# A change to a kernel

A Trainium2 kernel in raw Bass. Each change is traced through the code before it is run; then its result is given, and at the end why.

## The inputs

From the reference program:

~~~python
D_MODEL = 1024
BATCH = 1
SEQ = 1024
DEPTH = 2
DEC_BATCH = 8
DEC_SEQ = 8
PAST_LEN = 8192
PAGE_SIZE = 128
N_EVEN = (DEPTH + 1) // 2
N_ODD = DEPTH // 2
HEAD_DIM = 64
SB_HEADS = 8
SB_WIDTH = SB_HEADS * HEAD_DIM
SB_BLOCK = 128
SSM_WIDTH = D_MODEL // 2
SSM_GROUP = 16
SSM_GROUPS = SSM_WIDTH // SSM_GROUP
SSM_STATE = 64
DIL_PATTERNS = ((128, 1), (512, 4), (2048, 16))
DIL_HEADS = 4
DIL_WIDTH = DIL_HEADS * HEAD_DIM
DIL_BLOCK = 128
ML_HEADS = 4
ML_HEAD_DIM = 128
ML_WIDTH = ML_HEADS * ML_HEAD_DIM
ML_CHUNK = 64
D_FF = 4 * D_MODEL
ROPE_THETA = 10000.0
LN_EPS = 1e-5
DN_ALPHA = (2 * DEPTH) ** 0.25
DN_BETA = (8 * DEPTH) ** -0.25
EVEN_IN = 3 * SB_WIDTH + SSM_WIDTH
EVEN_OUT = SB_WIDTH + SSM_WIDTH
ODD_IN = 3 * len(DIL_PATTERNS) * DIL_WIDTH + 4 * ML_WIDTH + 2 * ML_HEADS
ODD_OUT = DIL_WIDTH + ML_WIDTH
kernel_name = "hybrid_sb_s5_dilated_mlstm_step"
~~~

The reference program's inputs, by name, type and shape:

~~~text
x_prompt: float32 [1, 1024, 1024]
x_sample: float32 [8, 8, 1024]
cache_sb_kv: float32 [1, 640, 128, 2, 8, 64]
state_ssm: float32 [1, 8, 2, 32, 64]
cache_dil0_kv: float32 [1, 8, 128, 2, 4, 64]
cache_dil1_kv: float32 [1, 8, 512, 2, 4, 64]
cache_dil2_kv: float32 [1, 8, 2048, 2, 4, 64]
state_mlstm_c: float32 [1, 8, 4, 128, 128]
state_mlstm_n: float32 [1, 8, 4, 128]
state_mlstm_m: float32 [1, 8, 4]
page_table: int32 [8, 64]
w_in_even: float32 [1, 1024, 2048]
w_out_even: float32 [1, 1024, 1024]
sb_bias: float32 [1, 8]
ssm_lambda_re: float32 [1, 32, 64]
ssm_lambda_im: float32 [1, 32, 64]
ssm_log_dt: float32 [1, 32]
ssm_b_re: float32 [1, 32, 64, 16]
ssm_b_im: float32 [1, 32, 64, 16]
ssm_c_re: float32 [1, 32, 16, 64]
ssm_c_im: float32 [1, 32, 16, 64]
ssm_d: float32 [1, 32, 16]
ssm_w_glu: float32 [1, 512, 512]
w_in_odd: float32 [1, 1024, 4360]
w_out_odd: float32 [1, 768, 1024]
mlstm_b_if: float32 [1, 2, 4]
ln_mix_g: float32 [2, 1024]
ln_mix_b: float32 [2, 1024]
ln_ffn_g: float32 [2, 1024]
ln_ffn_b: float32 [2, 1024]
ffn_w1: float32 [2, 1024, 4096]
ffn_w2: float32 [2, 4096, 1024]
~~~

## The kernel

This version passes the check below. Parts that the changes do not touch are left out, as marked.

~~~python
from contextlib import ExitStack
import numpy as np
import concourse.bass as bass
import concourse.mybir as mybir
F32 = mybir.dt.float32
I32 = mybir.dt.int32
F32R = mybir.dt.float32r
ALU = mybir.AluOpType
ACT = mybir.ActivationFunctionType
AX = mybir.AxisListType
P = 128
SEQ = 1024
DB, DS = 8, 8
# ... lines 14 to 16 left out
KD = D // P
TT = 9
# ... lines 19 to 23 left out
SBH, HD = 8, 64
# ... lines 25 to 33 left out
        self.nc, self.io, self.ctx = nc, io, ctx
# ... lines 35 to 47 left out
    def sem(self, name):
        self.sems.append(self.nc.alloc_semaphore(name))
        return self.sems[-1]
    def late_sem(self, name, value):
        sem = self.nc.alloc_semaphore(name)
# ... lines 53 to 58 left out
class HighWeights:
    def __init__(self, raw_at, first, second):
        self.raw_at, self.pieces = raw_at, (first, second)
# ... lines 62 to 64 left out
class Ahead:
    def __init__(self, K, name, shape, source, side="right", at=None):
        self.K, self.source, self.ctx = K, source, ExitStack()
        if at is None:
# ... lines 69 to 79 left out
def load_exp_and_ln(nc):
    nc.scalar.add_instruction(mybir.InstLoadActFuncSet(name=nc.get_next_instruction_name(), act_func_set_id=EXP_AND_LN,
                                                       engine=mybir.EngineType.Activation, ins=[], outs=[]))
class Chain:
    def __init__(self, eng, sem, base=0):
        self.eng, self.sem, self.n, self.base = eng, sem, 0, base
# ... lines 86 to 93 left out
def turn_and_project(K, T, xH, xL, qT_at, uT_at, I, space):
    nc, io = K.nc, K.io
    w_in = io["w_in_even"][0].rearrange("(k p) n -> p k n", p=P)
    RING, PIECES, NB = 4, 4, 6
    PK = KD // PIECES
    with ExitStack() as ctx:
        sb = lambda name, shape, dt=F32: ctx.enter_context(nc.sbuf_tensor("pe_" + name, shape, dt))
        at = lambda name, offset, dt: nc.alloc_sbuf_tensor_at("pe_" + name, [P, KD, HALF], dt, offset=offset)
# ... lines 102 to 108 left out
        raw, wL, wH = ([at(f"{n}{i}", places[i], dt) for i in range(4)] for n, places, dt in (("raw", raw_at, F32), ("wl", raw_at, F32R), ("wh", high_at, F32R)))
# ... lines 110 to 143 left out
        def high_tile(a, t):
            r = rows_of(t)
            for h in range(2):
                a.wait_ge(turned, 2 * t + h + 1)
                a.activation(xH[:, 4 * h:4 * h + 4, t * P:t * P + r], turn_b[h][:, :, 0:r], ACT.Copy).then_inc(x_high, 1)
        def low_tile(v, t):
            r = rows_of(t)
            for h in range(2):
                f, cols = slice(4 * h, 4 * h + 4), slice(t * P, t * P + r)
                v.wait_ge(x_high, 2 * t + h + 1)
                v.tensor_tensor(xL[:, f, cols], turn_b[h][:, :, 0:r], xH[:, f, cols].bitcast(F32), ALU.subtract).then_inc(x_low, 1)
        def copy(eng, which, run, split_tile, split_weights):
# ... lines 156 to 159 left out
            for i, u in enumerate(units):
# ... lines 161 to 168 left out
                if kind == "T" and SLABS[s][1] is T["uT"]:
# ... lines 170 to 180 left out
        with nc.Block() as block:
            @block.sync
            def _(sp):
# ... lines 184 to 187 left out
                def load_w(s):
                    if OWNER[s] is not None:
                        sp.wait_ge(done, last[OWNER[s]])
                    sp.dma_start(raw[HOME[s]][:, :, :], w_in[:, :, SLABS[s][0]:SLABS[s][0] + HALF]).then_inc(w_loaded[HOME[s]], 16)
# ... lines 192 to 240 left out
            def _(a):
                copy(a, 0, lambda o, i: a.activation(o, i, ACT.Copy).then_inc(copied[0], 1), high_tile, high_weights)
            @block.vector
            def _(v):
# ... lines 245 to 247 left out
                copy(v, 1, lambda o, i: v.tensor_copy(o, i).then_inc(copied[1], 1), low_tile, low_weights)
# ... lines 249 to 299 left out
        self.K = K
        sb = lambda name, shape, dt=F32: ctx.enter_context(K.nc.sbuf_tensor("si_" + name, shape, dt, side="right"))
# ... lines 302 to 316 left out
        io = self.K.io
        sp.dma_start(self.table[:, :], io["page_table"].rearrange("b n -> (b n)").rearrange("(a n) -> a n", a=1)).then_inc(self.table_loaded, 16)
        for c, b, at, src in row_blocks():
# ... lines 320 to 324 left out
        for c, b, at, src in row_blocks():
# ... lines 326 to 351 left out
def stick_both(K, T, I, factors):
    nc, io = K.nc, K.io
    blocks = prompt_blocks()
    NB, NU, CH = len(blocks), 2 * len(blocks), PIECE * P
    with ExitStack() as ctx:
        sb = lambda name, shape, dt=F32: ctx.enter_context(nc.sbuf_tensor("ss_" + name, shape, dt))
        newacc = sb("newacc", [P, 4, P])
        places = [next_left(nc)]
        sb("kv0", [P, 4, 2 * HW])
        places.append(next_left(nc))
        sb("kv1a", [P, 2, 2 * HW])
        kT = sb("kT", [P, 4, 2, 2, PAIRS, 2])
        places.append(next_left(nc))
        sb("kv1b", [P, 2, 2 * HW])
        assert tuple(places) == I.kv_at
# ... lines 367 to 385 left out
        to = ctx.enter_context(nc.psum_tensor("ss_to", [P, 512], F32))
# ... lines 387 to 400 left out
        first = lambda k: blocks[k][3] == blocks[k][1] + 1
        tick = lambda g: g + AHEAD
        copier = lambda u: int(first(u // 2))
        copies = lambda which, u: sum(copier(n) == which for n in range(u + 1))
        with nc.Block() as block:
# ... lines 406 to 555 left out
            def _(v):
# ... lines 557 to 585 left out
                def prompt_left(u):
                    n, i = width(u), u % 3
                    v.wait_ge(p_left, u + 1)
                    own = pl[:, i, CH - n:CH][:, ::-1]
                    if first(u // 2):
                        v.tensor_tensor_scan(own, own, hidden[:, CH - n:CH][:, ::-1], 1.0, ALU.mult, ALU.max).then_inc(p_summed, 1)
                    else:
                        v.wait_ge(p_carried, u - 1)
                        v.tensor_tensor_scan(own, own, none[:, 0:1].to_broadcast([P, n]), pl[:, i, CH:CH + 1],
# ... lines 595 to 601 left out
                def prompt_keep(k):
# ... lines 603 to 605 left out
                    if first(k):
# ... lines 607 to 650 left out
                for g in range(NSTEP + 1):
# ... lines 652 to 677 left out
                    if g == PAD_STEP:
                        assert next(space, "over") == "over"
# ... lines 680 to 689 left out
                assert next(pads, "over") == "over"
# ... lines 691 to 693 left out
            def _(p):
                def prompt_weigh(u):
# ... lines 696 to 701 left out
                    own = pz[:, u % 2, 0:n]
                    p.tensor_tensor(own, own, pl[:, u % 3, CH - n + 1:CH + 1], ALU.mult).then_inc(p_weights, 1)
# ... lines 704 to 719 left out
                assert next(zeros, "over") == "over"
# ... lines 721 to 795 left out
SG, SC, SS = 32, 16, 64
SJ = SG * SS // P
# ... lines 798 to 806 left out
NC = NCH + DB
# ... lines 808 to 811 left out
        self.K = K
        sb = lambda name, shape: ctx.enter_context(K.nc.sbuf_tensor("s5i_" + name, shape, F32, side="right"))
# ... lines 814 to 818 left out
        io, ld = self.K.io, self.loaded
        flat = lambda n: io[n][0].rearrange("g p -> (g p)").rearrange("(j p) -> p j", p=P)
        with self.K.nc.allow_non_contiguous_dma(reason="small"):
# ... lines 822 to 829 left out
class SpaceFactors:
    def __init__(self, K, I, ctx):
        self.K, self.I = K, I
        sb = lambda name, shape: ctx.enter_context(K.nc.sbuf_tensor("s5f_" + name, shape, F32, side="right"))
# ... lines 834 to 836 left out
        self.dt_set, self.lrdt_set, self.mag_set, self.red_set, self.trig_set, self.own = (
            K.sem("s5f_" + n) for n in ("dt", "lrdt", "mag", "red", "trig", "own"))
# ... lines 839 to 845 left out
        io = self.K.io
        with self.K.nc.allow_non_contiguous_dma(reason="small"):
# ... lines 848 to 861 left out
    def pads(self, v, T):
# ... lines 863 to 865 left out
        for q in range(4):
# ... lines 867 to 869 left out
            for r, (x, y, op) in enumerate(((0, 1, ALU.subtract), (1, 0, ALU.add))):
# ... lines 871 to 875 left out
                for a in range(2):
                    lo, own = SS * a, SC * a
                    step(v.tensor_tensor(self.pad(T, r, q)[lo:lo + SS, :, :, own:own + SC], wa[lo:lo + SS], wb[lo:lo + SS], op))
# ... lines 879 to 895 left out
    def vector(self, v):
        (dt, lrdt, mag, m8, den, rden, am1, t0, t1, t2, gr, gi, th, n_, red, ab, sn, cs_) = self.parts()
        lr, li, own = self.I.lam[:, 0, :], self.I.lam[:, 1, :], self.own
# ... lines 899 to 901 left out
        step = Chain(v, own)
        tt = lambda o, x, y, op: step(v.tensor_tensor(o, x, y, op))
        ts = lambda o, x, s1, s2, o1, o2=None: step(v.tensor_scalar(o, x, s1, s2, o1, o2) if o2 is not None else v.tensor_scalar(o, x, s1, None, o1))
        def beside(ins):
            ins.then_inc(own, 1)
# ... lines 907 to 960 left out
        while m < LC:
# ... lines 962 to 966 left out
            v.wait_ge(own, step.n)
# ... lines 968 to 990 left out
def state_space(K, T, I, F):
    nc, io = K.nc, K.io
    uT = T["uT"]
    K.sems.extend([I.loaded, F.c_loaded, F.h0_loaded])
    with ExitStack() as ctx:
        sb = lambda name, shape, dt=F32: ctx.enter_context(nc.sbuf_tensor("s5_" + name, shape, dt))
# ... lines 997 to 1011 left out
        outs = work[0:2 * DB, 0, 0:SJ * P].rearrange("p (j s) -> p j s", j=SJ)
# ... lines 1013 to 1018 left out
        G = [g.rearrange("p (r n) -> p r n", r=2) for g in (work[:, 0, 0:2 * QUARTER * NCH],
                                                            cpad[:, :, :, :].rearrange("p r j c -> p (r j c)"))]
# ... lines 1021 to 1023 left out
        S = {n: K.sem("s5_" + n) for n in ("padz", "kz", "caz", "own",
# ... lines 1025 to 1028 left out
        with nc.Block() as block:
            @block.sync
            def _(sp):
# ... lines 1032 to 1036 left out
                sp.dma_start(io["ssm_sample"][0].rearrange("b r g p -> (b r) (g p)").rearrange("q (j s) -> q j s", j=SJ), outs).then_inc(S["sto"], 16)
# ... lines 1038 to 1049 left out
            def _(a):
# ... lines 1051 to 1084 left out
                for q in range(4):
                    a.wait_ge(S["fturn"], 2 + q)
                    a.activation(outs[:, 4 * q:4 * q + 4, :], banks[3 if q % 2 else 7][0:2 * DB, :].rearrange("p (j s) -> p j s", j=4), ACT.Copy).then_inc(S["osem"], 1)
            @block.vector
            def _(v):
                own = S["own"]
                step = Chain(v, own)
                tt = lambda o, x, y, op: step(v.tensor_tensor(o, x, y, op))
                ts = lambda o, x, s1, s2, o1, o2=None: step(v.tensor_scalar(o, x, s1, s2, o1, o2) if o2 is not None else v.tensor_scalar(o, x, s1, None, o1))
                def beside(ins):
                    ins.then_inc(own, 1)
                    step.n += 1
                def output_weights():
# ... lines 1098 to 1102 left out
                    for r, op in enumerate((ALU.add, ALU.subtract)):
# ... lines 1104 to 1107 left out
                        v.wait_ge(own, step.n)
# ... lines 1109 to 1111 left out
                def forward(q):
# ... lines 1113 to 1121 left out
                    v.wait_ge(own, step.n)
                    beside(v.tensor_tensor(gr_, pa, pb, ALU.add))
                    beside(v.tensor_tensor(quarter(gi_), xi, er, ALU.mult))
                    v.wait_ge(own, step.n)
                    beside(v.tensor_tensor(quarter(pa), xr, ei, ALU.mult))
                    v.wait_ge(own, step.n)
# ... lines 1128 to 1133 left out
                    v.wait_ge(own, step.n)
# ... lines 1135 to 1268 left out
def gate_and_project(K, T, ahead):
    nc, io = K.nc, K.io
    GATES = [(0, 1), (1, 2), (3, 3), (6, 2)]
    NG = len(GATES)
    with ExitStack() as ctx:
        sb = lambda name, shape: ctx.enter_context(nc.sbuf_tensor("gp_" + name, shape, F32))
# ... lines 1275 to 1280 left out
        places = lambda x, s: x[:, tokens(s)].rearrange("p (t k) -> p t k", k=NC)
        with nc.Block() as block:
# ... lines 1283 to 1287 left out
            def _(v):
# ... lines 1289 to 1296 left out
                def close(s):
                    for f in range(4):
                        v.wait_ge(gates, 4 * s + f + 1)
                        out = K.xT[:, 4 + f, :].rearrange("p (k t) -> p t k", t=LC)[:, GATES[s][0]:GATES[s][0] + GATES[s][1], :]
                        v.tensor_tensor(out, places(y[:, f, :], s), places(sq[:, f, :], s), ALU.mult).then_inc(fin, 1)
# ... lines 1302 to 1332 left out
def project_and_norm(K, tag, weights, kt, residual, gain, bias, high_part, low, ahead, given=None, high_w=None):
    nc, io = K.nc, K.io
    LAG = 2
    with ExitStack() as ctx:
        sb = lambda name, shape: ctx.enter_context(nc.sbuf_tensor(f"{tag}_{name}", shape, F32))
# ... lines 1338 to 1344 left out
        x_high, x_split, w_high, w_split = (K.sem(f"{tag}_{n}") for n in ("xh", "xs", "wh", "ws"))
# ... lines 1346 to 1349 left out
        with nc.Block() as block:
# ... lines 1351 to 1367 left out
            def _(pe):
                def project(t):
                    r = rows_of(t)
                    for c in range(2):
# ... lines 1372 to 1377 left out
                        for k in range(kt):
                            if high_w is None:
                                mm = pe.matmul(out_b[u % 4][0:r, :], K.xT[:, k, ts], w[:, k, cs], start=(k == 0), stop=(k == kt - 1))
                                continue
                            if t == 0:
                                pe.wait_ge(w_split, c * kt + k + 1)
# ... lines 1384 to 1398 left out
                if high_w is None:
# ... lines 1400 to 1418 left out
            def _(v):
# ... lines 1420 to 1457 left out
                def low_tile(t):
                    ts = slice(t * P, t * P + rows_of(t))
                    v.wait_ge(x_high, t + 1)
                    v.tensor_tensor(high_part[:, 0:kt, ts], K.xT[:, 0:kt, ts], low[:, 0:kt, ts].bitcast(F32), ALU.subtract).then_inc(x_split, 1)
                def low_weights(c):
                    for k in range(kt):
                        cs = slice(c * 512, (c + 1) * 512)
                        v.wait_ge(w_high, c * kt + k + 1)
                        v.tensor_tensor(low_w[:, k, cs], w[:, k, cs], high_w.part(k)[:, cs].bitcast(F32), ALU.subtract).then_inc(w_split, 1)
                if high_w:
                    low_tile(0)
                    low_weights(0)
                    low_weights(1)
                    low_tile(1)
                for t in range(TT + LAG):
                    if high_w and t + 2 < TT:
                        low_tile(t + 2)
# ... lines 1475 to 1491 left out
            def _(a):
                def high_tile(t):
                    ts = slice(t * P, t * P + rows_of(t))
                    a.activation(low[:, 0:kt, ts], K.xT[:, 0:kt, ts], ACT.Copy).then_inc(x_high, 1)
                if high_w:
                    high_tile(0)
# ... lines 1498 to 1501 left out
                    high_tile(1)
                for t in range(TT + LAG):
                    if high_w and t + 2 < TT:
                        high_tile(t + 2)
# ... lines 1506 to 1533 left out
def feed_forward(K, tag, layer, xH, xL, first_w1, gain, bias, rows, behind=None):
    nc, io = K.nc, K.io
# ... lines 1536 to 1540 left out
    with ExitStack() as ctx:
        sb = lambda name, shape, dt=F32: ctx.enter_context(nc.sbuf_tensor(f"{tag}_{name}", shape, dt))
        raw, loaded = first_w1.w, first_w1.ready
        turn = behind is not None
# ... lines 1545 to 1548 left out
        w2_at = next_left(nc)
# ... lines 1550 to 1574 left out
        if turn:
            behind.settle({"w1h": w1h1_at, "w1l": w1l1_at, "w2": w2_at, "h": h_at, "hh": hh_at},
# ... lines 1577 to 1593 left out
        first = lambda i, c: isinstance(i, int) and i == 0 and c == 0
        final = lambda i, c: isinstance(i, int) and 2 * i + c == NFC - 1
        with nc.Block() as block:
            @block.sync
            def _(sp):
# ... lines 1599 to 1603 left out
                def body(i, c):
                    if not first(i, c):
                        sp.wait_ge(w1_split, count(i, c, 1, 1))
                        load_w2(i, c - 1)
                    if not first(i, c) and not final(i, c):
# ... lines 1609 to 1635 left out
            def _(pe):
# ... lines 1637 to 1641 left out
                def go_up(i, c):
                    s = c % 2
                    pe.wait_ge(w1_split, count(i, c, 1, 1))
                    for u in range(UP):
                        if first(i, c) and u < EARLY_UNITS:
# ... lines 1647 to 1705 left out
                def body(i, c):
                    go_up(i, c)
                    if not first(i, c) and not final(i, c):
# ... lines 1709 to 1722 left out
            def _(a):
# ... lines 1724 to 1734 left out
                def body(i, c):
                    if not first(i, c):
                        high_w2(i, c - 1, count(i, c, 32, 16))
                    for u in range(UP + 1):
                        if u < UP:
                            nn = THIRDS[u // KF][1]
                            if first(i, c) and u < EARLY_UNITS:
                                a.wait_ge(first_w1.early, u + 1)
                            a.wait_ge(up, count(i, c, UP, u + 1))
                            if not (first(i, c) and u < HSLOTS):
                                a.wait_ge(h_split, count(i, c, UP, u + 1 - HSLOTS))
                            a.activation(h[:, u % HSLOTS, 0:nn], up_b[(c * UP + u) % 4][:, 0:nn], ACT.Relu).then_inc(relu, 1)
                        if u >= 1:
                            f, (n0, nn) = (u - 1) % KF, THIRDS[(u - 1) // KF]
                            a.wait_ge(squared, count(i, c, UP, u))
                            if u == 1 and not first(i, c):
                                a.wait_ge(down, count(i, c - 1, DOWN))
                            a.activation(hh[:, c % 2, f, n0:n0 + nn], h[:, (u - 1) % HSLOTS, 0:nn], ACT.Copy).then_inc(h_high, 1)
                        if u == 1 and first(i, c):
# ... lines 1754 to 1756 left out
                    if not first(i, c) and not final(i, c):
# ... lines 1758 to 1771 left out
                for t in range(TT + LAG):
                    if turn and t == TT - 1:
                        a.wait_ge(down, (PAIR + 1) * DOWN)
                        a.wait_ge(turn_kept, 4)
                        behind.high_tile(a, 1)
                    if turn and t == TT + 1:
                        behind.high_tile(a, 2)
# ... lines 1779 to 1785 left out
                    if turn and t >= LAG:
                        keep_turned(t - LAG)
                        if t == LAG:
                            a.wait_ge(turn_kept, 2)
                            behind.high_tile(a, 0)
# ... lines 1791 to 1818 left out
            def _(v):
# ... lines 1820 to 1840 left out
                def body(i, c):
                    if not first(i, c):
                        low_w(w2_high, w2l, w2h, w2_split, i, c - 1)
                    for u in range(UP):
# ... lines 1845 to 1847 left out
                        if u == 1 and first(i, c):
# ... lines 1849 to 1851 left out
                    if first(i, c):
                        scale_rows()
                    if first(i, c) or final(i, c):
# ... lines 1855 to 1858 left out
                def last(i, c):
                    for t in range(TT + 1):
# ... lines 1861 to 1865 left out
                        if turn and t == TT - 1:
                            behind.low_tile(v, 1)
# ... lines 1868 to 1871 left out
                        if turn and t == 3:
                            behind.low_tile(v, 0)
# ... lines 1874 to 1877 left out
                    if turn:
# ... lines 1879 to 1881 left out
                        behind.low_tile(v, 2)
# ... lines 1883 to 1915 left out
WINDOWS = ((128, 1), (512, 4), (2048, 16))
DILH = 4
DW = DILH * HD
# ... lines 1919 to 1925 left out
    r, at = t * P // (SEQ // step), t * P % (SEQ // step)
    return slice(at * step + r, (at + P - 1) * step + r + 1, step)
class Split:
    def __init__(self, K, G, g, weights, wh, wl, xh, xl, first_xh, first_xl):
        at = lambda name, shape, offset: K.nc.alloc_sbuf_tensor_at(f"db{g}_{name}", shape, F32R, offset=offset)
        self.K, self.g, self.weights = K, g, weights
        self.wh, self.wl = at("wh", [P, KD, 2 * DW], wh), at("wl", [P, KD, 2 * DW], wl)
        self.xh, self.xl = ([at(f"{n}{i}", [P, KD, P], places[i]) for i in range(2)] for n, places in (("xh", xh), ("xl", xl)))
        self.first_xh, self.first_xl = at("xhf", [P, KD, P], first_xh), at("xlf", [P, KD, P], first_xl)
        self.x_high, self.x_split = (K.nc.alloc_semaphore(f"db{g}_{n}") for n in ("xh", "xs"))
    def count_pieces(self):
        self.w_high, self.w_split = (self.K.sem(f"db{self.g}_{n}") for n in ("wh", "ws"))
    def given(self, t):
        return self.K.xT[:, :, SEQ:NT] if t == TT - 1 else self.K.xT[:, :, tile_tokens(self.g, t)]
    def high(self, t):
        return self.xh[t % 2] if t else self.first_xh
    def low(self, t):
        return self.xl[t % 2] if t else self.first_xl
    def high_tile(self, a, t):
        r = rows_of(t)
        a.activation(self.high(t)[:, :, 0:r], self.given(t), ACT.Copy).then_inc(self.x_high, 1)
    def low_tile(self, v, t):
        r = rows_of(t)
        v.wait_ge(self.x_high, t + 1)
        v.tensor_tensor(self.low(t)[:, :, 0:r], self.given(t), self.high(t)[:, :, 0:r].bitcast(F32), ALU.subtract).then_inc(self.x_split, 1)
    def high_piece(self, a, k):
        a.wait_ge(self.weights.ready, 16)
        a.activation(self.wh[:, k, :], self.weights.w[:, k, :], ACT.Copy).then_inc(self.w_high, 1)
    def low_piece(self, v, k):
        v.wait_ge(self.w_high, k + 1)
        v.tensor_tensor(self.wl[:, k, :], self.weights.w[:, k, :], self.wh[:, k, :].bitcast(F32), ALU.subtract).then_inc(self.w_split, 1)
    def close(self):
        self.K.sems.extend([self.x_high, self.x_split])
class FirstGroup:
    def __init__(self, K, G, weights, ahead, second):
        self.K, self.G, self.weights, self.ahead, self.second = K, G, weights, ahead, second
        self.w_in = group_columns(K.io, 0)
        out_p, out_s = (K.io["dil0_prompt"][0, 0].rearrange("t c h d -> t c (h d)"),
                        K.io["dil0_sample"][0].rearrange("b s c h d -> (b s) c (h d)"))
        first = SEQ - WINDOWS[0][0]
        self.stores = {}
        for t in range(TT - 1):
            s = tile_tokens(0, t)
            if s.start >= first:
                self.stores[t] = (slice(0, P), out_p[s.start - first:s.stop - first:s.step])
# ... lines 1971 to 1976 left out
    def settle(self, places, qk_b, v_b, t_b, rows_stored):
        self.rows_stored = rows_stored
        K, G, nc = self.K, self.G, self.K.nc
        at = lambda name, shape, offset, dt=F32: nc.alloc_sbuf_tensor_at("dp_" + name, shape, dt, offset=offset)
        self.qk_b, self.v_b = qk_b, v_b
        self.t_b = [b[:, :].rearrange("p (c n) -> p c n", n=P) for b in t_b]
        tile = 4 * KD * P
        raw = G["dead_at"]
        self.w, self.wl, self.wh = self.weights.w, at("wl", [P, KD, 2 * DW], raw, F32R), at("wh", [P, KD, 2 * DW], raw + 4 * tile, F32R)
        self.xh = [at(f"xh{i}", [P, KD, P], offset, F32R) for i, offset in enumerate((raw + 8 * tile, places["w2"]))]
# ... lines 1987 to 1992 stand in the diff
        assert places["w1l"] == G["vd0_at"]
        (self.rope_ld, self.v_loaded, self.x_high, self.x_split, self.w_high, self.w_split, self.v_high, self.v_split,
         self.qk_done, self.v_done, self.products, self.rotated, self.v_copied, self.turned, self.copied, self.v_stored, self.q_kept) = (
            K.sem("dp_" + n) for n in ("ld", "vl", "xh", "xs", "wh", "ws", "vh", "vs2", "qk", "v", "ab", "rot", "vc", "trn", "cp", "vs", "qkp"))
        self.k_stored = [K.sem("dp_ks0"), K.sem("dp_ks1")]
    def given(self, t):
        return self.K.xT[:, :, SEQ:NT] if t == TT - 1 else self.K.xT[:, :, tile_tokens(0, t)]
    def load(self, sp):
        self.weights.start(sp)
        sp.dma_start(self.wv[:, :, :], self.w_in[:, :, 2 * DW:3 * DW]).then_inc(self.v_loaded, 16)
        sp.dma_start(self.rope[:, :, :, :], self.K.io["c_rope"][0]).then_inc(self.rope_ld, 16)
# ... lines 2004 to 2009 stand in the diff
            sp.wait_ge(self.v_copied, t + 1)
            sp.dma_start(dst[:, 1, :], G["vd"][0][part, t, :] if t < TT - 1 else G["vds"][0][:, :]).then_inc(self.v_stored, 16)
    def keys_stored(self, eng):
        for i in range(2):
            eng.wait_ge(self.k_stored[i], self.k_total[i])
    def all_stored(self, eng):
# ... lines 2016 to 2020 left out
    def project_qk(self, pe, t):
        r, xh, xl = rows_of(t), self.xh[t % 2], self.xl[t % 2]
        pe.wait_ge(self.x_split, t + 1)
        if t == 0:
            pe.wait_ge(self.w_split, KD)
# ... lines 2026 to 2032 left out
    def project_v(self, pe, t):
# ... lines 2034 to 2042 left out
        mm.then_inc(self.v_done, 1)
# ... lines 2044 to 2056 left out
    def low_pieces(self, v, ks):
        for k in ks:
            v.wait_ge(self.w_high, k + 1)
            v.tensor_tensor(self.wl[:, k, :], self.w[:, k, :], self.wh[:, k, :].bitcast(F32), ALU.subtract).then_inc(self.w_split, 1)
    def high_values(self, v):
        v.wait_ge(self.v_loaded, 16)
        v.tensor_copy(self.wvh[:, :, :], self.wv[:, :, :]).then_inc(self.v_high, 1)
    def low_values(self, v):
        v.wait_ge(self.v_high, 1)
        v.tensor_tensor(self.wvl[:, :, :], self.wv[:, :, :], self.wvh[:, :, :].bitcast(F32), ALU.subtract).then_inc(self.v_split, 1)
    def low_tile(self, v, t):
        r = rows_of(t)
        v.wait_ge(self.x_high, t + 1)
        v.tensor_tensor(self.xl[t % 2][:, :, 0:r], self.given(t), self.xh[t % 2][:, :, 0:r].bitcast(F32), ALU.subtract).then_inc(self.x_split, 1)
    def rope_products(self, v, t):
# ... lines 2072 to 2078 left out
        for n, dst in ((0, self.a), (1, self.b)):
            ins = v.tensor_tensor(dst[0:r, t % 2, :].rearrange("p (h x) -> p h x", x=HD // 2), halves,
                                  self.rope[0:r, t, n, :].unsqueeze(1).to_broadcast([r, 4 * DILH, HD // 2]), ALU.mult)
        ins.then_inc(self.products, 1)
    def vector(self, v):
        for t in range(1, TT):
            if 3 <= t + 1 < TT:
                self.low_tile(v, t + 1)
            self.rope_products(v, t)
            if t == 3:
                self.second.low_tile(v, 0)
# ... lines 2090 to 2092 left out
    def gpsimd(self, p):
# ... lines 2094 to 2105 left out
        p.wait_ge(self.v_done, TT)
        p.tensor_copy(self.G["qs"][0][:, :], self.qk[0:NSMP, (TT - 1) % 2, 0:DW]).then_inc(self.q_kept, 1)
        p.wait_ge(self.q_kept, 1)
    def high_tile(self, a, t):
        r = rows_of(t)
        if t >= 2:
            a.wait_ge(self.v_done, t - 1)
        a.activation(self.xh[t % 2][:, :, 0:r], self.given(t), ACT.Copy).then_inc(self.x_high, 1)
# ... lines 2114 to 2117 left out
    def scalar(self, a):
        G = self.G
        for t in range(TT + 1):
            if 3 <= t + 1 < TT:
                self.high_tile(a, t + 1)
            if t < TT:
                a.wait_ge(self.v_done, t + 1)
# ... lines 2125 to 2129 left out
            if t == 2:
                self.rows_stored(a)
                self.second.high_tile(a, 0)
# ... lines 2133 to 2135 left out
def dilated_both(K, G, g, weights, ahead, own, following, first):
    nc, io = K.nc, K.io
    tag = f"db{g}_"
    w_in = group_columns(io, g)
    qkT, vd, qs, qks, vds = G["qkT"][g % 2], G["vd"][g % 2], G["qs"][g], G["qks"][g], G["vds"][g]
    pqkT, pvd, oT, lseT = G["qkT"][1 - g % 2], G["vd"][1 - g % 2], G["oT"][g - 1], G["lseT"][g - 1]
    window, dil = WINDOWS[g]
    NTL = SEQ // P
    before = [tile_tokens(g - 1, t).start >= tile_step(g - 1) for t in range(NTL)]
    with ExitStack() as ctx:
# ... lines 2146 to 2152 stand in the diff
        z, pT = sb("z", [P, 2, DILH, 2 * P]), sb("pT", [P, DILH, 2 * P])
        values_high = ctx.enter_context(nc.sbuf_tensor(tag + "wvh", [P, KD // 2, DW], F32R))
        wvh = [values_high[:, k, :] for k in range(KD // 2)] + [fp32r(f"wvh{i}", [P, DW], at)[:, :] for i, at in enumerate(G["loose_at"])]
        wvl = fp32r("wvl", [P, KD, DW], wv_at)
        mask = sb("mask", [P, 2 * P])
        m, l, rl, lse = (sb(n, [P, 2, DILH]) for n in ("m", "l", "rl", "lse"))
        qk_b = [ps(f"q{i}", [P, 512]) for i in range(2)]
        v_b, t_b = ps("v", [P, 512]), ps("t", [P, 4, P])
        z_b, pt_b, ol_b = ps("z", [P, DILH, 2 * P]), ps("pt", [P, 2, 2 * P]), ps("ol", [P, 4, P])
        o_b, l_b = ol_b[:, 0:2, :], ol_b[0:DILH, 2, :]
        ld, qk_done, v_done, products, rotated, v_copied, turned, copied, v_stored, q_kept = (
            K.sem(tag + n) for n in ("ld", "qk", "v", "ab", "rot", "vc", "trn", "cp", "vs", "qkp"))
# ... lines 2165 to 2171 stand in the diff
        low_key = lambda u: P * (0 if before[u] else 1)
        def stores(t):
            if t == TT - 1:
                return [(slice(0, NSMP), out_s[:, :, :])]
            first = SEQ - min(window, SEQ)
            s = tile_tokens(g, t)
            return [(slice(0, P), out_p[s.start - first:s.stop - first:s.step])] if s.start >= first else []
        k_total, v_total = [0, 0], 0
        k_at = {}
        for t in range(TT):
            k_total[t % 2] += 16 * len(stores(t))
            k_at[t] = k_total[t % 2]
            v_total += 16 * len(stores(t))
# ... lines 2185 to 2191 stand in the diff
                    ahead.start(sp)
                if first is not None:
                    first.all_stored(sp)
                for t in range(TT):
                    for part, dst in stores(t):
                        sp.wait_ge(rotated, t + 1)
                        sp.dma_start(dst[:, 0, :], qk[part, t % 2, DW:2 * DW]).then_inc(k_stored[t % 2], 16)
# ... lines 2199 to 2204 left out
            def _(pe):
                def project_qk(t):
# ... lines 2207 to 2210 left out
                    for k in range(KD):
                        if t == 0:
                            pe.wait_ge(w_split, k + 1)
                        high, low = own.high(t)[:, k, 0:r], own.low(t)[:, k, 0:r]
# ... lines 2215 to 2217 left out
                def project_v(t):
# ... lines 2219 to 2221 left out
                    for k in range(KD):
                        if t == 0:
                            pe.wait_ge(v_split, k + 1)
                        high, low = own.high(t)[:, k, 0:r], own.low(t)[:, k, 0:r]
                        for n, (x, wk) in enumerate(((high, wvh[k]), (low, wvh[k]), (high, wvl[:, k, :]))):
                            mm = pe.matmul(v_b[0:r, 0:DW], x, wk, start=(k == 0 and n == 0), stop=(k == KD - 1 and n == 2))
                    mm.then_inc(v_done, 1)
# ... lines 2229 to 2285 left out
            def _(v):
                step = Chain(v, dv)
                def rope_products(t):
# ... lines 2289 to 2293 left out
                    for n, dst in ((0, a_), (1, b_)):
                        ins = v.tensor_tensor(dst[0:r, :].rearrange("p (h x) -> p h x", x=HD // 2), halves,
                                              rope[0:r, t, n, :].unsqueeze(1).to_broadcast([r, 4 * DILH, HD // 2]), ALU.mult)
# ... lines 2297 to 2314 left out
                                    rl[:, u % 2, :].unsqueeze(2).to_broadcast([P, DILH, 2 * P - lo]), ALU.mult).then_inc(probs, 1)
                def log_sum(u):
                    v.wait_ge(lg, u + 1)
                    if u >= 2:
                        v.wait_ge(l_turned, u - 1)
                    v.tensor_tensor(lse[:, u % 2, :], l[:, u % 2, :], m[:, u % 2, :], ALU.add).then_inc(lse_ready, 1)
                    v.wait_ge(lse_ready, u + 1)
# ... lines 2322 to 2327 stand in the diff
                v.wait_ge(mask_ld, 16)
                v.wait_ge(ld, 16)
                if first is not None:
                    first.keys_stored(v)
# ... lines 2332 to 2338 stand in the diff
                        following.low_tile(v, 0)
                    if t < NTL:
                        scale(t)
                        log_sum(t)
            @block.gpsimd
            def _(p):
                for t in range(TT):
# ... lines 2346 to 2356 left out
                p.wait_ge(v_done, TT)
# ... lines 2358 to 2360 left out
            def _(a):
                def keep_values(t):
                    a.wait_ge(v_done, t + 1)
# ... lines 2364 to 2387 left out
                def keep_output(u):
                    a.wait_ge(out_done, u + 1)
                    a.activation(oT[:, :, tile_tokens(g - 1, u)], o_b, ACT.Copy).then_inc(o_copied, 1)
                def high_tile(t):
                    if t >= 2:
                        a.wait_ge(v_done, t - 1)
                    own.high_tile(a, t)
# ... lines 2395 to 2408 stand in the diff
                        following.high_tile(a, 0)
                    if t < NTL:
                        exponents(t)
                    if 0 <= t - 2 < NTL:
                        keep_output(t - 2)
                    if 0 <= t - 1 < NTL:
                        keep_weights(t - 1, 0)
# ... lines 2416 to 2430 left out
def last_prompt_and_rows(K, G, weights, next_weights, first_keys):
    nc, io = K.nc, K.io
    tag, g = "dl_", 2
    qkT, vd, oT, lseT = G["qkT"][g % 2], G["vd"][g % 2], G["oT"][g], G["lseT"][g]
    NTL, ZN = SEQ // P, 3
    before_tile = [tile_tokens(g, t).start >= tile_step(g) for t in range(NTL)]
    low_key = lambda u: P * (0 if before_tile[u] else 1)
    w_in = io["w_in_odd"][0].rearrange("(k p) n -> p k n", p=P)
    Mrow, cols, wold = G["Mrow"], G["cols"], G["wold"]
    with ExitStack() as ctx:
        sb = lambda name, shape: ctx.enter_context(nc.sbuf_tensor(tag + name, shape, F32))
# ... lines 2442 to 2444 left out
        m, sums, rl, lse = (sb(n, [P, ZN, DILH]) for n in ("m", "sums", "rl", "lse"))
# ... lines 2446 to 2448 left out
        mask_ld, logits, z_ready, m_ready, exps, probs, lse_ready, w_turned, pT_ready, out_done, o_copied, l_turned, l_copied, own, lg = (
            K.sem(tag + n) for n in ("mld", "lgt", "z", "m", "e", "p", "lse", "t", "pT", "o", "oc", "lt", "lc", "dv", "lg"))
        at = [K.x_at]
# ... lines 2452 to 2457 left out
        gs, before, end_m, ends, one, m_out, wo = (row(n, [MH, NSMP]) for n in ("gs", "bf", "em", "ends", "one", "mo", "wo"))
# ... lines 2459 to 2466 left out
        with nc.Block() as block:
            @block.sync
            def _(sp):
                sp.dma_start(mask[:, :], io["c_bandmask"][1]).then_inc(mask_ld, 16)
                sp.wait_ge(zeroed, 1)
                for a in range(2):
                    col = MC0 + 3 * MW + a * MH
                    sp.dma_start(wif[:, :, 32 * a:32 * a + MH], w_in[:, :, col:col + MH]).then_inc(ld, 16)
# ... lines 2475 to 2560 left out
            def _(v):
                mine, step = Chain(v, own), Chain(v, dv)
# ... lines 2563 to 2574 left out
                def scale(u):
                    lo = low_key(u)
                    v.wait_ge(exps, u + 1)
                    mine(v.reciprocal(rl[:, u % ZN, :], sums[:, u % ZN, :]))
# ... lines 2579 to 2583 left out
                    v.tensor_tensor(lse[:, u % ZN, :], sums[:, u % ZN, :], m[:, u % ZN, :], ALU.add).then_inc(lse_ready, 1)
# ... lines 2585 to 2593 left out
                def decay():
# ... lines 2595 to 2599 left out
                    assert step.n == DECAYED
# ... lines 2601 to 2647 left out
            def _(a):
# ... lines 2649 to 2671 left out
                for t in range(NTL + 3):
# ... lines 2673 to 2683 left out
                    if 1 <= t <= NTL:
                        a.wait_ge(probs, t)
                        a.activation(sums[:, (t - 1) % ZN, :], sums[:, (t - 1) % ZN, :], ACT.Ln).then_inc(lg, 1)
                    if t < NTL:
# ... lines 2688 to 2691 left out
                        for h in range(DILH):
                            ins = a.activation(z[:, t % ZN, h, lo:], z[:, t % ZN, h, lo:], ACT.Exp, accum_out=sums[:, t % ZN, h:h + 1])
# ... lines 2694 to 2701 left out
def dilated_combine(K, tag, oT, lse, cT, slices, beside=None):
    nc, io = K.nc, K.io
    ntok = cT.shape[2]
    with ExitStack() as ctx:
        sb = lambda name, shape: ctx.enter_context(nc.sbuf_tensor(tag + name, shape, F32))
# ... lines 2707 to 2815 left out
def mlstm_project(K, G, first_slab):
    nc, io = K.nc, K.io
    w_in = io["w_in_odd"][0].rearrange("(k p) n -> p k n", p=P)
# ... lines 2819 to 2848 left out
    with ExitStack() as ctx:
        sb = lambda name, shape: ctx.enter_context(nc.sbuf_tensor("mp_" + name, shape, F32))
# ... lines 2851 to 2894 left out
        with nc.Block() as block:
# ... lines 2896 to 2939 left out
            def _(pe):
                def unit(i):
# ... lines 2942 to 2953 left out
                    elif n is not None:
# ... lines 2955 to 3031 left out
            def _(a):
                load_exp_and_ln(nc)
                def copy(i):
                    s, kind, f, n = units[i]
                    b, r = banks[i % NB], rows_of(f) if n is None else P
# ... lines 3037 to 3048 left out
                def load(s):
                    col = SLABS[s][1]
                    a.dma_start(slab[s % 2][:, :, :], w_in[:, :, col:col + MSLAB]).then_inc(w_loaded[s % 2], 16)
# ... lines 3052 to 3182 left out
def mlstm_states(K, G, ahead):
    nc, io = K.nc, K.io
# ... lines 3185 to 3194 left out
    with ExitStack() as ctx:
        sb = lambda name, shape: ctx.enter_context(nc.sbuf_tensor("mc_" + name, shape, F32))
# ... lines 3197 to 3227 left out
        s_ld, tin, cin, s_sc, ms_, s_ex, s_pr, s_nd, ur, s_hr, s_ht, s_hc, pre, to, co, s_sto, nin, kr, pd = (
            K.sem("ms_" + n) for n in ("ld", "tin", "cin", "sc", "ms", "ex", "pr", "nd", "ur", "hr", "ht", "hc", "pre",
                                       "to", "co", "sto", "nin", "kr", "pd"))
# ... lines 3231 to 3234 left out
        with nc.Block() as block:
# ... lines 3236 to 3277 left out
            def _(pe):
# ... lines 3279 to 3360 left out
                for s in range(STEPS):
# ... lines 3362 to 3367 left out
                    if sample_at(s, 8) is not None:
                        new_states(sample_at(s, 8), 2)
                    if sample_at(s, 0) is not None:
                        sample_scores(sample_at(s, 0))
                    for q in range(2):
                        if sample_at(s, 9 + q) is not None:
                            state_out(sample_at(s, 9 + q), q)
                        if sample_at(s, 3 + q) is not None:
                            state_in(sample_at(s, 3 + q), q)
                    if sample_at(s, 5) is not None:
# ... lines 3378 to 3380 left out
                    if sample_at(s, 6) is not None:
# ... lines 3382 to 3385 left out
                    if sample_at(s, 7) is not None:
# ... lines 3387 to 3397 left out
            def _(p):
# ... lines 3399 to 3420 left out
                for u in range(2, NU):
# ... lines 3422 to 3427 left out
                    if sample_at(u, 2) is not None:
                        place_queries(sample_at(u, 2))
                    if sample_at(u, 4) is not None:
# ... lines 3431 to 3434 left out
            def _(v):
# ... lines 3436 to 3513 left out
                for s in range(STEPS):
# ... lines 3515 to 3518 left out
                    if sample_at(s, 8) is not None:
# ... lines 3520 to 3522 left out
                    if sample_at(s, 1) is not None:
                        sample_exponents(sample_at(s, 1))
                    if sample_at(s, 3) is not None:
                        sample_weights(sample_at(s, 3))
                    if sample_at(s, 6) is not None:
# ... lines 3528 to 3537 left out
                    if sample_at(s, 7) is not None:
# ... lines 3539 to 3546 left out
            def _(a):
# ... lines 3548 to 3569 left out
                for s in range(STEPS):
# ... lines 3571 to 3583 left out
                    if sample_at(s, 8) is not None:
                        keep_sample(sample_at(s, 8))
                    if sample_at(s, 2) is not None:
                        sample_exponents(sample_at(s, 2))
                    for q in range(2):
                        if sample_at(s, 10 + q) is not None:
                            state_out(sample_at(s, 10 + q), q)
                        if sample_at(s, 4 + q) is not None:
# ... lines 3592 to 3617 left out
def program(nc, io):
    with ExitStack() as ctx:
        K = Kernel(nc, io, ctx)
        with ExitStack() as even:
# ... lines 3622 to 3649 left out
            dead_at = next_left(nc)
# ... lines 3651 to 3658 left out
        G = {"dead_at": dead_at, "top_at": top, "qs_at": top - 3 * 4 * DW}
# ... lines 3660 to 3662 left out
        G["oT_at"] = dead_at + kept_bytes
        G["lseT_at"] = G["oT_at"] + 3 * 4 * 2 * SEQ
        qkT0_at = G["lseT_at"] + 3 * 4 * SEQ
        vd1_at = qkT0_at + 4 * 4 * SEQ
        G["vd0_at"] = vd1_at + 4 * (TT - 1) * DW + VD_ROOM
        group1_at = top - 3 * 4 * (3 * DW + 2 * NSMP + NSMP) - group_bytes
        G["qkT"] = [nc.alloc_sbuf_tensor_at("qkT0", [P, 4, SEQ], F32, offset=qkT0_at), nc.alloc_sbuf_tensor_at("qkT1", [P, 4, SEQ], F32, offset=K.x_at)]
        G["vd"] = [nc.alloc_sbuf_tensor_at(f"vd{i}", [P, TT - 1, DW], F32, offset=at) for i, at in enumerate((G["vd0_at"], vd1_at))]
        w1_at, w2_at, tile = group1_at, K.x_at + 4 * 4 * SEQ, 4 * KD * P
        outs, sums, rest = G["oT_at"], G["lseT_at"], w2_at + group_bytes
# ... lines 3673 to 3679 stand in the diff
        w1.close()
        ffn.close()
        odd = ctx.enter_context(ExitStack())
        each = lambda name, shape: [odd.enter_context(nc.sbuf_tensor(f"{name}{g}", shape, F32, side="right")) for g in range(3)]
        odd.enter_context(nc.sbuf_tensor("sample_rows", [P, 9 * DW], F32, side="right"))
        G["oTs"], G["lseTs"] = each("oTs", [P, 2, NSMP]), each("lseTs", [DILH, NSMP])
        G["loose_at"] = [G["qs_at"], G["qs_at"] - 3 * 4 * DW] + [nc._sbuf_addr_for_side("right") + i * 4 * DW for i in range(2)]
# ... lines 3687 to 3690 left out
        with ExitStack() as dil:
            sb = lambda name, shape: dil.enter_context(nc.sbuf_tensor(name, shape, F32))
            assert next_left(nc) == G["oT_at"]
            G["oT"] = [sb(f"oT{g}", [P, 2, SEQ]) for g in range(3)]
            assert next_left(nc) == G["lseT_at"]
            G["lseT"] = [sb(f"lseT{g}", [DILH, SEQ]) for g in range(3)]
            assert next_left(nc) == qkT0_at
# ... lines 3698 to 3700 left out
            assert nc._sbuf_addr_for_side("right") == group1_at
            assert kept_at == dead_at
            dilated_both(K, G, 1, weights[1], weights[2], splits[1], splits[2], first)
# ... lines 3704 to 3750 left out
        outs = [io["y_prompt"][0, t * P:(t + 1) * P, :] for t in range(TT - 1)] + [io["y_sample"].rearrange("b s d -> (b s) d")]
        feed_forward(K, "f1", 1, high[:, :, :], low[:, :, :], w1, io["ln_ffn_g"][1], io["ln_ffn_b"][1], outs)
# ... lines 3753 to 3775 left out
def group_weights(K, g, at=None):
    return Ahead(K, f"group{g}_w", [P, KD, 2 * DW], group_columns(K.io, g)[:, :, 0:2 * DW], at=at)
VD_ROOM = 960
def group_columns(io, g):
    return io["w_in_odd"][0].rearrange("(k p) n -> p k n", p=P)[:, :, g * 3 * DW:(g + 1) * 3 * DW]
# ... lines 3781 to 3794 left out
def constants():
# ... lines 3796 to 3807 left out
    rope = np.zeros((3, P, TT, 2, HD // 2), np.float32)
    for g, (_, dil) in enumerate(WINDOWS):
# ... lines 3810 to 3814 left out
        rope[g] = np.stack([np.cos(ang), np.sin(ang)], 1).reshape(TT, P, 2, HD // 2).transpose(1, 0, 2, 3)
    c["c_rope"] = rope
    own = [j <= i, (j <= i) & ((i - j) % (WINDOWS[2][1] // tile_step(2)) == 0)]
    c["c_bandmask"] = np.stack([np.concatenate([np.where(j >= i, 0, NEG), np.where(o, 0, NEG)], 1) for o in own]).astype(np.float32)
# ... lines 3819 to 3844 left out
    arrays, io = {}, {}
# ... lines 3846 to 3848 left out
        io[name] = nc.dram_tensor(f"in_{name}", a.shape, _mybir.dt.from_np(a.dtype), kind="ExternalInput").ap()
    for name, a in constants().items():
        arrays[name] = a
        io[name] = nc.dram_tensor(name, a.shape, _mybir.dt.from_np(a.dtype), kind="ExternalInput").ap()
    for name, shape in _OUTS:
        io[name] = nc.dram_tensor(f"out_{name}", shape, _mybir.dt.float32, kind="ExternalOutput").ap()
# ... lines 3855 to 3857 left out
~~~

## The check

Each version is built for the chip and then run in the instruction-level simulator with its race detector on. The run must end, and the outputs must be finite and agree with the reference within bounds. A version can fail by a data race, a semaphore race, a deadlock, NaN or inf, wrong values, a read of memory that it has not written, or a refusal by the build. The simulator fills memory that was never written with NaN and refuses most reads of bytes that still belong to an earlier tile.

## Change 1, to the kernel above

~~~diff
--- before.py
+++ after.py
@@ -1987,6 +1987,8 @@
         self.xl = [at(f"xl{i}", [P, KD, P], offset, F32R) for i, offset in enumerate((raw + 9 * tile, places["w2"] + tile))]
         self.wv, self.wvl = at("wv", [P, KD, DW], places["w1h"]), at("wvl", [P, KD, DW], places["w1h"], F32R)
         self.wvh = at("wvh", [P, KD, DW], G["top_at"] - 4 * KD * DW, F32R)
+        self.next_wv_at, self.next_v_loaded = places["w2"], K.sem("dp_nvl")
+        self.next_wv = at("nwv", [P, KD, DW], places["w2"])
         self.rope = at("rope", [P, TT, 2, HD // 2], places["h"])
         self.a, self.b = (at(n, [P, 2, 2 * DW], places["w2"] + (2 + i) * tile) for i, n in enumerate(("a", "b")))
         self.qk = at("qk", [P, 2, 2 * DW], places["hh"])
@@ -2004,6 +2006,8 @@
     def sync(self, sp):
         G = self.G
         self.ahead.start(sp)
+        sp.wait_ge(self.v_done, TT - 1)
+        sp.dma_start(self.next_wv[:, :, :], group_columns(self.K.io, 1)[:, :, 2 * DW:3 * DW]).then_inc(self.next_v_loaded, 16)
         for t, (part, dst) in self.stores.items():
             sp.wait_ge(self.rotated, t + 1)
             sp.dma_start(dst[:, 0, :], self.qk[part, t % 2, DW:2 * DW]).then_inc(self.k_stored[t % 2], 16)
@@ -2146,7 +2150,11 @@
         sb = lambda name, shape: ctx.enter_context(nc.sbuf_tensor(tag + name, shape, F32))
         ps = lambda name, shape: ctx.enter_context(nc.psum_tensor(f"{tag}ps_{name}", shape, F32))
         wv_at = next_left(nc)
-        w, wv, rope = weights.w, sb("wv", [P, KD, DW]), sb("rope", [P, TT, 2, HD // 2])
+        w, wv = weights.w, sb("wv", [P, KD, DW])
+        if first is not None:
+            assert first.next_wv_at == wv_at
+            wv = first.next_wv
+        rope = sb("rope", [P, TT, 2, HD // 2])
         a_, b_, qk = sb("a", [P, 2 * DW]), sb("b", [P, 2 * DW]), sb("qk", [P, 2, 2 * DW])
         fp32r = lambda name, shape, at: nc.alloc_sbuf_tensor_at(tag + name, shape, F32R, offset=at)
         wh, wl = own.wh, own.wl
@@ -2165,7 +2173,7 @@
         mask_ld, logits, z_ready, m_ready, exps, probs, lse_ready, w_turned, pT_ready, out_done, o_copied, l_turned, l_copied, dv, lg = (
             K.sem(tag + n) for n in ("mld", "lgt", "z", "m", "e", "p", "lse", "t", "pT", "o", "oc", "lt", "lc", "dv", "lg"))
         k_stored = [K.sem(tag + "ks0"), K.sem(tag + "ks1")]
-        v_loaded = K.sem(tag + "vl")
+        v_loaded = K.sem(tag + "vl") if first is None else first.next_v_loaded
         v_high, v_split = (K.sem(tag + n) for n in ("vh", "vs2"))
         x_split, w_split = own.x_split, own.w_split
         out_p, out_s = io[f"dil{g}_prompt"][0, 0].rearrange("t c h d -> t c (h d)"), io[f"dil{g}_sample"][0].rearrange("b s c h d -> (b s) c (h d)")
@@ -2185,7 +2193,8 @@
         with nc.Block() as block:
             @block.sync
             def _(sp):
-                sp.dma_start(wv[:, :, :], w_in[:, :, 2 * DW:3 * DW]).then_inc(v_loaded, 16)
+                if first is None:
+                    sp.dma_start(wv[:, :, :], w_in[:, :, 2 * DW:3 * DW]).then_inc(v_loaded, 16)
                 sp.dma_start(mask[:, :], io["c_bandmask"][0 if g - 1 < 2 else 1]).then_inc(mask_ld, 16)
                 sp.dma_start(rope[:, :, :, :], io["c_rope"][g]).then_inc(ld, 16)
                 if ahead is not None:
@@ -2322,6 +2331,8 @@
                 if following is None:
                     for k in range(KD):
                         own.low_piece(v, k)
+                else:
+                    own.low_tile(v, 1)
                 for k in range(KD):
                     v.wait_ge(v_high, k + 1)
                     v.tensor_tensor(wvl[:, k, :], wv[:, k, :], wvh[k].bitcast(F32), ALU.subtract).then_inc(v_split, 1)
@@ -2332,7 +2343,7 @@
                 for t in range(TT):
                     if t < NTL:
                         centre(t)
-                    if t + 1 < TT:
+                    if t + 1 < TT and not (t == 0 and following is not None):
                         own.low_tile(v, t + 1)
                     rope_products(t)
                     if t == TT - 1 and following is not None:
@@ -2395,14 +2406,16 @@
                 if following is None:
                     for k in range(KD):
                         own.high_piece(a, k)
+                else:
+                    high_tile(1)
                 a.wait_ge(v_loaded, 16)
                 for k in range(KD):
                     a.activation(wvh[k], wv[:, k, :], ACT.Copy).then_inc(v_high, 1)
                 load_exp_and_ln(nc)
-                if following is None:
-                    a.wait_ge(w_split, KD)
                 for t in range(TT + 1):
-                    if t + 1 < TT:
+                    if t + 1 < TT and not (t == 0 and following is not None):
+                        if following is None and t == 1:
+                            a.wait_ge(w_split, KD)
                         high_tile(t + 1)
                     if t == TT - 1 and following is not None:
                         a.wait_ge(v_done, TT - 1)
@@ -3673,7 +3686,7 @@
         weights = [group_weights(K, 0, dead_at), group_weights(K, 1, group1_at), group_weights(K, 2, outs + 2 * tile)]
         splits = [None,
                   Split(K, G, 1, weights[1], w2_at, w1_at, (rest, sums + tile), (dead_at, sums + 2 * tile), rest, K.x_at),
-                  Split(K, G, 2, weights[2], w1_at, w2_at, (sums + 2 * tile, outs + 4 * tile), (dead_at, outs + 5 * tile), sums + 2 * tile, sums + tile)]
+                  Split(K, G, 2, weights[2], w1_at, w2_at, (sums + 2 * tile, rest), (outs + 5 * tile, dead_at), sums + 2 * tile, sums + tile)]
         splits[1].count_pieces()
         first = FirstGroup(K, G, weights[0], weights[1], splits[1])
         feed_forward(K, "f0", 0, high[:, :, :], low[:, :, :], w1, io["ln_ffn_g"][0], io["ln_ffn_b"][0], x_spill, first)
~~~

### Trace

1. The hunks in order.
- `FirstGroup.settle`: adds semaphore `dp_nvl` and an F32 tensor `next_wv` [P, KD, DW] at `places["w2"]`.
- `FirstGroup.sync`: adds an SP wait `v_done >= TT - 1`, then a DMA of group 1's value weights into `next_wv`, placed before the stores.
- `dilated_both` head: for group 1, `wv` becomes `first.next_wv`, with an assert on `wv_at`.
- `v_loaded` is `dp_nvl` for group 1, and the block's own load of `wv` is skipped.
- Vector: group 1 runs `own.low_tile(v, 1)` before the `wvl` loop and skips it at t == 0.
- Scalar: group 1 runs `high_tile(1)` before the `wvh` copies. Group 2's `a.wait_ge(w_split, KD)` moves from before the loop to t == 1.
- `Split` of group 2: `xh[1]` moves from `outs + 4 * tile` to `rest`, and `xl` becomes `(outs + 5 * tile, dead_at)`.

2. Bytes under `next_wv`. `tile = 4 * 8 * 128` = 4096 and `next_wv` takes 8 * 256 * 4 = 8192 bytes, so it covers w2 to w2 + 2 tiles. FirstGroup's `xh[1]` is at `places["w2"]` and `xl[1]` at `places["w2"] + tile`. Both lie under it. `a` starts at w2 + 2 tiles and is clear.

3. Is the new DMA ordered after every use of `xh[1]` and `xl[1]`? Odd tiles 1, 3, 5, 7 use slot 1; tile 8 uses slot 0. `project_v` ends in `mm.then_inc(self.v_done, 1)`, so `v_done >= 8` means tile 7's value projection has finished. The Trainium skill, PSUM page, states that matmuls complete in program order, so `project_qk(7)` is covered if it precedes `project_v(7)`. The passing `high_tile` reuses a slot on `v_done, t - 1` alone, which fits that order, though the PE order is left out. The scalar write of `xh[1]` and the vector write of `xl[1]` for tile 7 precede `pe.wait_ge(self.x_split, t + 1)`. The wait on 8 closes this.

4. Can SP's new wait block for ever? `first = SEQ - 128` = 896, so the stores behind it are tile 7 and at most the sample tile. Reaching `v_done` = 8 needs tiles 0 to 7, and a store of tile 7 can only gate later reuse of `qk` slot 1. `rows_stored(a)` at t == 2 waits on row stores whose position on SP is left out. No printed line closes a cycle.

5. The assert `first.next_wv_at == wv_at` compares `w2_at` from `feed_forward` with `next_left(nc)` in `dilated_both`; the sizes between are left out. `sb("wv", ...)` is still allocated, so later offsets are unchanged. Group 1 reads `wv` after `a.wait_ge(v_loaded, 16)`, and the name read is the one the DMA wrote. `wvl` at `wv_at` is written after `v_high, k + 1`. One DMA uses `dp_nvl`, with one wait for 16.

6. Group 1's early tile 1. `high_tile(1)` writes `xh[1]` at `sums + tile` and takes `x_high` from 1 to 2, tile 0 having been done by `self.second.high_tile(a, 0)`. `low_tile(v, 1)` waits `x_high >= 2`, writes `xl[1]` at `sums + 2 * tile`, and takes `x_split` to 2. The loops resume with tile 2 at t = 1 and end with tile 8 at t = 7, so counts stay in tile order. Before, both writes followed only `v_loaded` or `v_high`, the mask and rope loads and `first.keys_stored(v)`. The low write now precedes `keys_stored`. The stores read FirstGroup's `qk` at `places["hh"]`, whose offset against `sums + 2 * tile` is left out. This remains a possible race and is not shown by the printed lines.

7. Address arithmetic, with D = `oT_at` = `outs`. `sums` = D + 3 * 4 * 2 * 1024 = D + 24576 = D + 6 tiles. `qkT0_at` = D + 9 tiles. `weights[2]` is [P, 8, 512] F32 = 16384 bytes at `outs + 2 * tile`, so it covers D + 2 to D + 6 tiles. `oT[0]` covers D to D + 2 tiles, `oT[1]` D + 2 to D + 4, and `oT[2]` D + 4 to D + 6. The old `xh[1]` (D + 4) and `xl[1]` (D + 5) lay in the raw weights, which explains the old wait `w_split, KD` before tile 1.

8. Group 2, tile 1. `high_tile(1)` at t = 0 now writes `rest`, outside the raw weights. `rest` was group 1's `xh[0]`, last used by tile 8 in the previous block. `low_tile(v, 1)` writes `xl[1]` = `dead_at`, group 1's `xl[0]`, also last used in that block. Group 2's tile 0 still uses `first_xh` = `sums + 2 * tile` and `first_xl` = `sums + tile`, which are unchanged. Neither write touches D + 2 to D + 6.

9. Group 2, tile 2. `low(2)` = `xl[0]` = D + 5 tiles, the bytes of `weights.w[:, 6:8, :]` (2048 bytes per k). Are the readers finished? Scalar at t = 1 waits `w_split >= 8`, then `v_done >= 1`, then writes `xh[0]` and raises `x_high` to 3. `low_tile(v, 2)` waits `x_high >= 3`. So all eight `low_piece` reads, and through `w_high` all `high_piece` reads, precede the write. The moved wait closes it. `w_split` reaches 8 from vector's prologue, which needs only scalar's `high_piece` calls, so there is no cycle.

10. Does the moved wait leave another scalar write uncovered? `keep_output` in group 2 writes `oT[1]`, D + 2 to D + 4, raw weights k = 0 to 3. Its first call is at t = 2, after the wait at t = 1. At t = 0 scalar runs `exponents(0)` on `z`; `keep_weights` starts at t = 1, after the wait. The `lseT[1]` write lands at D + 7 tiles = `first_xl`, which tile 0 reads; its lines are left out. `log_sum(0)` follows `rope_products(0)` on vector, and the change does not move tile 0's slots.

11. Slot reuse in group 2. Tile 3 rewrites `rest` and `dead_at` after `v_done >= 2`, and tile 8 rewrites slot 0 after `v_done >= 7`. `xl` inherits these waits through `x_high`. `xl[0]` sits in `oT[2]`, which `last_prompt_and_rows` writes in a later block. Whether group 2 has an `ahead` load at all, and whether it lands on `rest` or `dead_at`, is left out. `dead_at` was already in use from tile 2 and is now used from tile 1; `rest` is new to group 2.

12. Operands. F32 DMA from SP without a cast, and scalar and vector ops on SBUF with unchanged dtypes, are all legal. No space is added beyond one semaphore.

13. Weighing. No printed line yields a fault. The riskiest new access is the DMA over FirstGroup's `xh[1]` and `xl[1]`, closed by `sp.wait_ge(self.v_done, TT - 1)`. Next is `xl[0]` over the raw weights, closed by `a.wait_ge(w_split, KD)` at t == 1. The remaining doubts are unseen overlaps at `rest` and `sums + 2 * tile`, which would show as a data race, and the assert, which would be a build refusal. The forecast is a pass.

Verdict before the run: it passes the check (chance of passing: 69 in 100).

### Result

The version passed the check. It also gave the right result on a Trainium2 chip.

## Why change 1 passed

A near version read memory that it had not written, or went out of bounds:

~~~text
RuntimeError: Attempt to read data for sbuf tensor db1_wv (id: 180) accessed memory that's potentially conflicting with
  - dp_nwv_25833 (line 1980, 
~~~

From that version to this one:

~~~diff
--- before.py
+++ after.py
@@ -2151,5 +2151,9 @@
         ps = lambda name, shape: ctx.enter_context(nc.psum_tensor(f"{tag}ps_{name}", shape, F32))
         wv_at = next_left(nc)
-        w, wv, rope = weights.w, sb("wv", [P, KD, DW]), sb("rope", [P, TT, 2, HD // 2])
+        w, wv = weights.w, sb("wv", [P, KD, DW])
+        if first is not None:
+            assert first.next_wv_at == wv_at
+            wv = first.next_wv
+        rope = sb("rope", [P, TT, 2, HD // 2])
         a_, b_, qk = sb("a", [P, 2 * DW]), sb("b", [P, 2 * DW]), sb("qk", [P, 2, 2 * DW])
         fp32r = lambda name, shape, at: nc.alloc_sbuf_tensor_at(tag + name, shape, F32R, offset=at)
@@ -2171,5 +2175,4 @@
         k_stored = [K.sem(tag + "ks0"), K.sem(tag + "ks1")]
         v_loaded = K.sem(tag + "vl") if first is None else first.next_v_loaded
-        assert first is None or first.next_wv_at == wv_at
         v_high, v_split = (K.sem(tag + n) for n in ("vh", "vs2"))
         x_split, w_split = own.x_split, own.w_split
~~~

The change moves the load of group 1's value weights into `FirstGroup.sync`. The DMA writes `self.next_wv`, a tensor made by `at("nwv", [P, KD, DW], places["w2"])`, and group 1 skips its own load under `if first is None:`.

The deciding rule comes from the message: the simulator refuses most reads that do not use the tensor under which the bytes were written. An equal address is not enough.

The near version kept `wv` as `sb("wv", [P, KD, DW])` and only asserted `first.next_wv_at == wv_at`. With its load skipped, no printed line wrote `db1_wv`, and its bytes belonged to `dp_nwv_25833`, which is the pair the message names. The refused read is likely the scalar copy `a.activation(wvh[k], wv[:, k, :], ACT.Copy)`, the first printed read after `a.wait_ge(v_loaded, 16)`. In the original kernel the same allocation was safe because the block's own DMA wrote it under that name.

The line `wv = first.next_wv` makes the readers use the written tensor. The `sb` call stays, so `rope` and later tiles keep their offsets. No chip run of the near version is shown; its addresses and its wait were the same.

The overwrite of `xh[1]` and `xl[1]` (8192 bytes) is held back by `sp.wait_ge(self.v_done, TT - 1)`, which is 8, after tile 7.

The trace in hindsight. The forecast was right. Step 5 held the deciding fact, "the name read is the one the DMA wrote", but step 13 did not rank it as a risk. Steps 3 and 9 closed the two overwrites.

One sentence of step 6 is false: before the change the scalar write of tile 1 did not follow the mask and rope waits or `first.keys_stored(v)`, which stand on vector, and the low write followed `centre(0)` as well, so "both writes followed only" does not hold. The step's doubt about the early low write was fair on the printed lines; the run reported no race there. The other steps hold, recounted.

Steps 3, 4, 5, 6, 10 and 11 rested partly on left-out lines: the PE order, `rows_stored`, the sizes behind the assert, the offset of `places["hh"]`, the `lseT[1]` write and group 2's `ahead`. Step 3 also leaned on the passing `high_tile`. The build settles the assert. The run shows no deadlock and no reported race at `rest`, `dead_at` or `sums + 2 * tile`; the chip run gave the right result without proving those orders.

To carry over. When a load moves into an earlier phase and lands in a tensor placed by offset, check that every later reader uses that same tensor object, since the simulator refuses most reads through another tensor at the same address. Check also that the DMA waits for the last reader of the tiles it overwrites.
